# A change to a kernel

A Trainium2 kernel in Tile. Each change is traced through the code before it is run; then its result is given, and at the end why.

## The inputs

From the reference program:

~~~python
D_MODEL = 2048
BATCH = 1
SEQ = 256
DEPTH = 1
MEM_LEN = 256
DA_HEADS = 4
DA_HEAD_DIM = 128
DA_V_DIM = 2 * DA_HEAD_DIM
RET_HEADS = 4
RET_QK_DIM = 128
RET_V_DIM = 256
MIX_WIDTH = DA_HEADS * DA_V_DIM + RET_HEADS * RET_V_DIM
COL_SIZES = (
    DA_HEADS * 2 * DA_HEAD_DIM,
    DA_HEADS * 2 * DA_HEAD_DIM,
    DA_HEADS * DA_V_DIM,
    RET_HEADS * RET_QK_DIM,
    RET_HEADS * RET_QK_DIM,
    RET_HEADS * RET_V_DIM,
    RET_HEADS * RET_V_DIM,
)
IN_COLS = sum(COL_SIZES)
XATTN_HEADS = 4
XATTN_HEAD_DIM = D_MODEL // XATTN_HEADS
D_FF = ((8 * D_MODEL + 3 * 256 - 1) // (3 * 256)) * 256
BLOCK = 128
CHUNK = 128
NORM_EPS = 1e-6
NEG_INF = -1e30
D_MIX = D_MODEL
GM_WIDTH = D_MIX // 2
LRU_WIDTH = D_MIX - GM_WIDTH
GM_HEADS = 8
GM_HEAD_DIM = GM_WIDTH // GM_HEADS
LRU_HEADS = 8
LRU_BLOCK = LRU_WIDTH // LRU_HEADS
LRU_CONV = 4
LRU_C = 8.0
FFN_MULT = 3
D_FF_2 = FFN_MULT * D_MODEL
FFN_CONV = 3
IN_COLS_2 = 2 * GM_WIDTH + 2 * LRU_WIDTH
RMS_EPS = 1e-6
def setup_inputs(seed=0):
    out = dict(first_inputs(seed))
    for name, value in second_inputs(seed + 1).items():
        if name != "x":
            out[name + "_2"] = value
    return out
def setup_inputs(seed=0):
    import zlib
    import numpy as np
    out = dict(_drawn_inputs(seed))
    spreads = {}
    factors = {'lambda_q1': 5.186,
     'da_subln_g': 4.008,
     'norm_x_g': 8.0,
     'norm_mem_g': 8.0,
     'norm_ffn_g': 3.709,
     'gm_v_g_2': 3.795,
     'gm_v_b_2': 21.742,
     'lru_ba_2': 26.86,
     'lru_bx_2': 8.0,
     'ffn_conv_b_2': 4.709}
    for name, (base, spread) in spreads.items():
        noise = np.random.default_rng([zlib.crc32(name.encode()), seed]).standard_normal(out[name].shape)
        drawn = base * np.exp(spread * noise) if base else spread * noise
        out[name] = __import__('jax').numpy.asarray(drawn.astype(out[name].dtype))
    for name, factor in factors.items():
        out[name] = (out[name] * factor).astype(out[name].dtype)
    return out
~~~

## The kernel

This version passes the check below. Parts that the changes do not touch are left out, as marked.

~~~python
import math
from contextlib import ExitStack
import concourse.bass as bass
import concourse.tile as tile
from concourse import mybir
from concourse._compat import with_exitstack
F32 = mybir.dt.float32
F32R = mybir.dt.float32r
I32 = mybir.dt.int32
AF = mybir.ActivationFunctionType
ALU = mybir.AluOpType
AX = mybir.AxisListType
PSUM = bass.MemoryType.PSUM
P = 128
S = 256
D = 2048
KT = D // P
EPS = 1e-6
LN_EPS = 1e-5
LOOKAHEAD = 4
TAIL = 5
_COLS = [
    ("norm_mix_g", 16), ("norm_x_g", 16), ("norm_mem_g", 16), ("norm_ffn_g", 16),
    ("norm_f_g", 16), ("norm1_g_2", 16), ("norm2_g_2", 16), ("final_g_2", 16),
    ("da_subln_g", 2), ("lru_conv_w_2", 32), ("lru_conv_b_2", 8), ("lru_ba_2", 8),
    ("lru_bx_2", 8), ("lru_lambda_2", 8), ("gm_out_g_2", 8), ("lru_out_g_2", 8),
    ("ffn_conv_w_2", 288), ("ffn_conv_b_2", 96),
# ... lines 28 to 30 left out
_OFF = {}
_n = 0
for _name, _w in _COLS:
    _OFF[_name] = _n
    _n += _w
NPAR = _n
@with_exitstack
def tile_kernel(ctx, tc, x, xT, mem, memT, par, alibi, rdecay, ident_d, bc_rows, gm_wsT,
                lru_wa, lru_wx, w_in_f, w_in_t, w_o, w_xq, w_xk, w_xv, w_xo, w_gate, w_up, w_down,
                w_in2_f, w_in2_t, w_out2, w_up2, w_down2, out):
    nc = tc.nc
    V, A, T, G = nc.vector, nc.scalar, nc.tensor, nc.gpsimd
    cpool = ctx.enter_context(tc.tile_pool(name="cpool", bufs=1))
    wraw = ctx.enter_context(tc.tile_pool(name="wraw", bufs=3))
    whi = ctx.enter_context(tc.tile_pool(name="whi", bufs=5))
    wlo = ctx.enter_context(tc.tile_pool(name="wlo", bufs=5))
    tpool = ctx.enter_context(tc.tile_pool(name="tpool", bufs=58))
    spool = ctx.enter_context(tc.tile_pool(name="spool", bufs=8))
    psg = ctx.enter_context(tc.tile_pool(name="psg", bufs=2, space=PSUM))
    pss = ctx.enter_context(tc.tile_pool(name="pss", bufs=4, space=PSUM))
    cnt = [0]
    def nm(s):
        cnt[0] += 1
        return f"{s}_{cnt[0]}"
    def ft():
        return tpool.tile([P, 2, S], F32, tag="t", name=nm("f"))
    def rt():
        return tpool.tile([P, 2, S], F32R, tag="t", name=nm("r"))
    def flat(f):
        return f.rearrange("p a b -> p (a b)")
    class Pair:
        def __init__(self, joined):
            self.t = [rt(), rt()]
            self.joined = joined
        def hi(self, k):
            return self.t[k][:, 0, :] if self.joined else self.t[0][:, k, :]
        def lo(self, k):
            return self.t[k][:, 1, :] if self.joined else self.t[1][:, k, :]
        def both(self, k):
            return flat(self.t[k])
        def fill(self, src, gcols=None):
            if gcols is None and not self.joined:
                split(self.t[0], self.t[1], src)
            else:
                for k in range(2):
                    split(self.hi(k), self.lo(k), src[:, k, :], None if gcols is None else gcols[k])
            return self
    def st(n=2):
        return spool.tile([P, 8], F32, tag="s", name=nm("s"), bufs=32)[:, :n]
    def sps():
        return pss.tile([P, 512], F32, tag="p", name=nm("pp"))
    pr = cpool.tile([P, NPAR], F32, name="pr")
    xt = cpool.tile([P, 2, D], F32, name="xt")
    ident = cpool.tile([P, P], F32, name="ident")
    ones = cpool.tile([P, P], F32, name="ones")
    nc.sync.dma_start(out=pr[:, 0:16], in_=par[:, 0:16])
    mhalf = cpool.tile([P, 2], F32, name="mhalf")
# ... lines 88 to 90 left out
    def col(name, i=0):
        o = _OFF[name] + i
        return pr[:, o:o + 1]
    def cols(name, i, n):
        o = _OFF[name] + i
        return pr[:, o:o + n]
    def split(hi, lo, src, gcol=None):
        if gcol is None:
            A.copy(hi, src)
            V.tensor_tensor(lo, src, hi.bitcast(F32), ALU.subtract)
        else:
            A.activation(hi, src, AF.Identity, scale=gcol)
            V.scalar_tensor_tensor(lo, src, gcol, hi.bitcast(F32), ALU.mult, ALU.subtract)
    def xpose_split(src, c, gcols=None, joined=False):
        pt = sps().rearrange("p (k s) -> p k s", k=2)
        for k in range(2):
            for t in range(2):
                T.transpose(pt[:, k, t * P:(t + 1) * P], src[t][:, c + k * P:c + (k + 1) * P], ident)
        return Pair(joined).fill(pt, gcols)
    def mm3(out, lh, rh, start, stop):
        T.matmul(out, lhsT=lh[0], rhs=rh[0], start=start, stop=False)
        T.matmul(out, lhsT=lh[0], rhs=rh[1], start=False, stop=False)
        T.matmul(out, lhsT=lh[1], rhs=rh[0], start=False, stop=stop)
    def rsqrt(v, n):
        y = st(n)
        G.tensor_tensor(y, v, mhalf[:, :n], ALU.pow)
        return y
    class Sq:
        def __init__(self, pieces):
            self.n = pieces
            self.acc = spool.tile([P, 2, 8], F32, tag="sq", name=nm("sq"), bufs=8)[:, :, :pieces]
        def add(self, t, i, ap):
            junk = spool.tile([P, 512], F32, tag="junk", name=nm("junk"), bufs=1)[:, :ap.shape[-1]]
            A.activation(junk, ap, AF.Square, accum_out=self.acc[:, t, i:i + 1])
        def mean(self, n):
            v = st()
            V.tensor_reduce(v, self.acc, AX.X, ALU.add)
            return v
        def rstd(self, n, eps=EPS):
            v = self.mean(n)
            V.tensor_scalar(v, v, 1.0 / n, eps, ALU.mult, ALU.add)
            return rsqrt(v, 2)
    def rows(c):
        d = flat(ft())[:, 0:S]
        for t in range(2):
            V.tensor_scalar(d[:, t * P:(t + 1) * P], ident, c[:, t:t + 1], None, ALU.mult)
        ps = sps()
        T.matmul(ps[:, 0:S], lhsT=ones, rhs=d, start=True, stop=True)
        r = spool.tile([P, S], F32, tag="rows", name=nm("rows"), bufs=3)
        A.copy(r, ps[:, 0:S])
        return r
    def bc2(r):
        return r.unsqueeze(1).to_broadcast([P, 2, S])
    seq = [(w_in_f, 0, u) for u in range(2)]
    for i in range(2):
        seq += [(w_in_f, g, u) for g in (2 * i, 2 * i + 1, 4 + 2 * i, 5 + 2 * i) for u in range(2)
                if g > 0]
        seq += [(w_in_t, i, u) for u in range(4)]
    seq += [(w_in_f, g, u) for g in range(8, 12) for u in range(2)]
    seq += [(w_in_t, g, u) for g in range(2, 6) for u in range(4)]
    seq += [(w_o, g, u) for g in range(4) for u in range(4)]
    seq += [(w_xk, g, u) for g in range(8) for u in range(2)]
    seq += [(w_xv, g, u) for g in range(4) for u in range(4)]
    seq += [(w_xq, g, u) for g in range(8) for u in range(2)]
    seq += [(w_xo, g, u) for g in range(4) for u in range(4)]
    for g0, g1 in [(0, 6), (6, 11)]:
        seq += [(w, g, u) for g in range(g0, g1) for w in (w_gate, w_up) for u in range(4)]
        seq += [(w_down, g, u) for g in range(4) for u in range(g0, g1)]
    seq += [(w_in2_t, 2 + g, u) for g in range(2) for u in range(4)]
    seq += [(w_in2_f, 4 + g, u) for g in range(4) for u in range(2)]
    seq += [(w_in2_f, g, u) for g in range(4) for u in range(2)]
    seq += [(w_in2_t, g, u) for g in range(2) for u in range(4)]
    seq += [(w_out2, g, u) for g in range(4) for u in range(4)]
    for i in range(2):
        seq += [(w_up2, g + o, u) for g in range(12 * i, 12 * i + 12) for o in (0, 24) for u in range(2)]
        seq += [(w_down2, g, u) for g in range(4) for u in range(6 * i, 6 * i + 6)]
    feed = []
    pos = [0, 0]
    raws, last = [], [None]
    def fetch():
        w, g, u = seq[pos[0]]
        raw = wraw.tile([P, 2048], F32, tag="w", name=nm("w"))
        n = 2 if pos[0] == 0 else 1
        for i in range(n):
            c = slice(2048 // n * i, 2048 // n * (i + 1))
            last[0] = nc.sync.dma_start(out=raw[:, c], in_=w[g, u][:, c])
        raws.append(raw)
        pos[0] += 1
    def push():
        w, g, u = seq[pos[1] // 2]
        h = pos[1] % 2
        if not raws:
            fetch()
        r = raws[0][:, 1024 * h:1024 * h + 1024]
        if h == 1:
            raws.pop(0)
        pos[1] += 1
        if pos[1] > 2 * len(seq) - TAIL:
            hi, lo = [flat(rt()) for _ in range(2)], [flat(rt()) for _ in range(2)]
            for k in range(2):
                split(hi[k], lo[k], r[:, 512 * k:512 * k + 512])
        else:
            hi = whi.tile([P, 1024], F32R, tag="h", name=nm("wh"))
            lo = wlo.tile([P, 1024], F32R, tag="l", name=nm("wl"))
            split(hi, lo, r)
        feed.append((w, g, u, h, hi, lo))
    def half(w, g, u, h, n):
        while pos[1] < 2 * len(seq) and len(feed) < 1 + LOOKAHEAD:
            push()
        w_, g_, u_, h_, hi, lo = feed.pop(0)
        assert w_ is w and (g_, u_, h_) == (g, u, h)
        if isinstance(hi, list):
            return hi, lo
        hi, lo = [t.rearrange("p (k n) -> p k n", n=n) for t in (hi, lo)]
        return [hi[:, k, :] for k in range(1024 // n)], [lo[:, k, :] for k in range(1024 // n)]
    bg = []
    def tick():
        for g in list(bg):
            try:
                next(g)
            except StopIteration:
                bg.remove(g)
    def spawn(gen, delay=0):
        def late():
            for _ in range(delay):
                yield
            yield from gen
        bg.append(late())
    def need(lst, i):
        while lst[i] is None:
            assert bg
            tick()
        return lst[i]
    def gemm_fm(wap, g, acts):
        ps = psg.tile([P, 2, 512], F32, tag="g", name=nm("pg"))
        nu = len(acts) // 4
        for u in range(nu):
            for h in range(2):
                hi, lo = half(wap, g, u, h, 256)
                ops = [need(acts, 4 * u + 2 * h + k // 2) for k in range(4)]
                begin, end = u == 0 and h == 0, u == nu - 1 and h == 1
                def full(m, k, stop):
                    T.matmul(ps[:, m, :], lhsT=hi[k][:, m * P:(m + 1) * P], rhs=ops[k].both(k % 2),
                             start=begin and k == 0, stop=stop, skip_group_check=True)
                def low(m, k):
                    T.matmul(ps[:, m, S:], lhsT=lo[k][:, m * P:(m + 1) * P], rhs=ops[k].hi(k % 2),
                             start=False, stop=False, skip_group_check=True)
                for m in range(2):
                    wide_first = begin or (m == 0 and not end)
                    if wide_first:
                        for k in range(4):
                            full(m, k, False)
                    for k in range(4):
                        low(m, k)
                    if not wide_first:
                        for k in range(4):
                            full(m, k, end and k == 3)
                tick()
        return ps
    def gemm_tm(wap, g, acts, k0=0, ps=None, tail=0):
        if ps is None:
            ps = psg.tile([P, 2, 512], F32, tag="g", name=nm("pg"))
            ps = [ps[:, 0, :], ps[:, 1, :]]
        nu = len(acts) // 2
        later = []
        for u in range(nu):
            for h in range(2):
                hi, lo = half(wap, g, k0 + u, h, 512)
                a = need(acts, 2 * u + h)
                def part(t, u=u, h=h, hi=hi, lo=lo, a=a):
                    tsl = slice(t * P, (t + 1) * P)
                    for k in range(2):
                        mm3(ps[t], (a.hi(k)[:, tsl], a.lo(k)[:, tsl]), (hi[k], lo[k]),
                            u == 0 and h == 0 and k == 0, u == nu - 1 and h == 1 and k == 1)
                part(0)
                if 2 * u + h < 2 * nu - tail:
                    part(1)
                else:
                    later.append(part)
                tick()
        if tail:
            return lambda: [f(1) for f in later]
        return ps
    def evac_fm(ps, r):
        f = ft()
        A.copy(f, ps[:, :, S:])
        V.tensor_tensor(f, ps[:, :, 0:S], f, ALU.add)
        V.tensor_tensor(f, f, bc2(need(r, 0)), ALU.mult)
        return f
    def evac_tm(ps, c, func=AF.Identity):
        res = []
        for t in range(2):
            f = flat(ft())
            A.activation(f, ps[t], func, scale=need(c, 0)[:, t:t + 1])
            res.append(f)
        return res
    def evac_split(ps, c):
        res = []
        for t in range(2):
            hi, lo = flat(rt()), flat(rt())
            split(hi, lo, ps[t], need(c, 0)[:, t:t + 1])
            res.append((hi, lo))
        return res
    def xs(t, g):
        return xt[:, t, 512 * g:512 * g + 512]
    xrow = [xt[:, 0, :], xt[:, 1, :]]
    def add_x(ps, g):
        for t in range(2):
            V.tensor_tensor(xs(t, g), xs(t, g), ps[t], ALU.add)
    def operands(g, acts, gcols):
        for p in range(2):
            c = 4 * g + 2 * p
            acts[2 * g + p] = xpose_split(xrow, P * c, [gcols[:, c + j:c + j + 1] for j in range(2)], True)
            yield
    def next_in(g, acts, sq, gcols, after=None):
        if acts is not None:
            for _ in operands(g, acts, gcols):
                pass
        for t in range(2):
            sq.add(t, g, xs(t, g))
        if after is not None:
            after(g)
        yield
    def stats(sq, rc, rr=None):
        rc[0] = sq.rstd(D)
        if rr is not None:
            yield
            rr[0] = rows(rc[0])
        yield
    def load(src, p):
        f = ft()
        nc.sync.dma_start(out=f, in_=src[:, 2 * p:2 * p + 2, :])
        return f
    def load_split(f, gname, p, sq):
        a = Pair(True).fill(f, [col(gname, 2 * p + j) for j in range(2)])
        s = ft()
        A.activation(s, f, AF.Square)
        if sq:
            G.tensor_tensor(sq[0], sq[0], s, ALU.add)
        else:
            sq.append(s)
        return a
    def col_stats(sq, n):
        tot = sps()
        for t in range(2):
            for j in range(2):
                T.matmul(tot[:, t:t + 1], lhsT=sq[:, j, t * P:(t + 1) * P],
                         rhs=ones[:, 0:1], start=(j == 0), stop=(j == 1))
        v = st()
        V.tensor_scalar(v, tot[:, 0:2], 1.0 / n, EPS, ALU.mult, ALU.add)
        return rsqrt(v, 2)
    fs, h_a, sq1 = [], [None] * 8, []
    def x_gen():
        n = 0
        for step in "LWLLSWLLS,SWLLS,SLS,SS":
            if step == "L":
                fs.append(load(xT, len(fs)))
            elif step == "W":
                fetch()
            elif step == "S":
                h_a[n] = load_split(fs[n], "norm_mix_g", n, sq1)
                n += 1
            else:
                yield
    spawn(x_gen())
    tick()
    nc.sync.dma_start(out=ident, in_=ident_d)
    nc.sync.dma_start(out=pr[:, 16:], in_=par[:, 16:])
    def big(src):
        a = [ft(), ft()]
        for i in range(2):
            nc.sync.dma_start(out=a[i], in_=src[:, 2 * i:2 * i + 2, :])
        return a
    ps_q = gemm_fm(w_in_f, 0, h_a)
    al = big(alibi)
    rs1c = [col_stats(sq1[0], D)]
    rs1 = [rows(rs1c[0])]
    lam_init = 0.8 - 0.6 * math.exp(-0.3 * 0)
    neglam = cpool.tile([P, 1], F32, name="neglam")
    gda = cpool.tile([P, 2], F32, name="gda")
    def lambda_gen():
        lp = st()
        V.tensor_tensor(lp, cols("lambda_q1", 0, 2), cols("lambda_k1", 0, 2), ALU.mult)
        V.tensor_scalar(gda, cols("da_subln_g", 0, 2), 1.0 - lam_init, None, ALU.mult)
        yield
        lps = sps()
        T.matmul(lps[:, 0:2], lhsT=ones, rhs=lp, start=True, stop=True)
        le = st()
        A.activation(le, lps[:, 0:2], AF.Exp)
# ... lines 380 to 389 left out
        sq = Sq(1)
# ... lines 391 to 399 left out
    def parts(pair, sl):
        return [w[:, sl] for w in pair]
    def split_new(src):
        hi, lo = (flat(rt())[:, :src.shape[-1]] for _ in range(2))
        split(hi, lo, src)
        return hi, lo
# ... lines 406 to 459 left out
    def ret_scores(h, q, k):
        ps = sps()
        mm3(ps[:, 0:S], parts(k, slice(0, P)), q, True, True)
        mm3(ps[:, S:S + P], parts(k, slice(P, S)), parts(q, slice(P, S)), True, True)
        f = flat(ft())[:, 0:3 * P]
        V.tensor_tensor(f[:, 0:S], ps[:, 0:S], rd[h // 2][:, h % 2, :], ALU.mult)
        V.tensor_tensor(f[:, S:S + P], ps[:, S:S + P], rd[h // 2][:, h % 2, 0:P], ALU.mult)
        pT = split_new(f)
        rp[h] = pT
        yield
    def ret_av(h, v):
        ro[h] = av_stage(rp[h], v, (h % 2) * 256)
        yield
    def ret_gate(h, sr):
        for t in range(2):
            V.tensor_tensor(ro[h][:, t, :], ro[h][:, t, :], sr[t][:, 256 * (h % 2):256 * (h % 2) + 256],
                            ALU.mult)
        yield
        mixed[4 + h] = xpose_split([ro[h][:, 0, :], ro[h][:, 1, :]], 0)
        yield
# ... lines 480 to 500 left out
    def mem_gen():
# ... lines 502 to 504 left out
        for p in range(KT // 2):
            hm_a[p] = load_split(fm[p], "norm_mem_g", p, sqm)
            if p + 2 < KT // 2:
                fm.append(load(memT, p + 2))
            yield
        yield
# ... lines 511 to 514 left out
        yield
    spawn(mem_gen(), 2)
    sqx = Sq(4)
    hx_a = [None] * 8
    rsxc, rsx = [None], [None]
    for g in range(4):
        add_x(gemm_tm(w_o, g, mixed), g)
        spawn(next_in(g, None, sqx, None), 1)
    def chain(gens):
        for g in gens:
            yield from g
    xk = []
    for g in range(8):
        ps = gemm_fm(w_xk, g, hm_a)
        if g == 1:
            spawn(stats(sqx, rsxc, rsx))
        xk.append(Pair(False).fill(evac_fm(ps, rsm)))
    xv = []
    for g in range(4):
        if g == 3:
            spawn(chain([operands(i, hx_a, cols("norm_x_g", 0, 16)) for i in range(4)]))
        xv.append(evac_split(gemm_tm(w_xv, g, hm_a), rsmc))
    xo = [None] * 8
    def x_head(g, q, k, v):
        ps = sps().rearrange("p (t k) -> p t k", t=2)
        for t in range(2):
            for m in range(4):
                a, b = q[m // 2], k[m // 2]
                mm3(ps[:, t, :], parts((a.hi(m % 2), a.lo(m % 2)), slice(t * P, (t + 1) * P)),
                    (b.hi(m % 2), b.lo(m % 2)), m == 0, m == 3)
        mx = st()
        V.tensor_reduce(mx, ps, AX.X, ALU.max)
        V.tensor_scalar(mx, mx, -(512 ** -0.5), None, ALU.mult)
        sm = st()
        e = ft()
        for t in range(2):
            A.activation(e[:, t, :], ps[:, t, :], AF.Exp, bias=mx[:, t:t + 1], scale=512 ** -0.5,
                         accum_out=sm[:, t:t + 1])
        yield
# ... lines 554 to 557 left out
        yield
        pt = sps().rearrange("p (k q) -> p k q", k=2)
        for kt in range(2):
            for t in range(2):
                T.transpose(pt[:, kt, t * P:(t + 1) * P], e[:, t, kt * P:(kt + 1) * P], ident)
        pT = Pair(False).fill(pt)
        yield
        for mp in range(2):
            po = sps().rearrange("p (m q) -> p m q", m=2)
            for m in range(2):
                c = (2 * mp + m) * P
                for kt in range(2):
                    mm3(po[:, m, :], parts(v[kt], slice(c, c + P)), (pT.hi(kt), pT.lo(kt)),
                        kt == 0, kt == 1)
            xo[2 * g + mp] = Pair(False).fill(po)
            yield
    for g in range(4):
        xq = [Pair(False).fill(evac_fm(gemm_fm(w_xq, 2 * g + j, hx_a), rsx)) for j in range(2)]
        spawn(x_head(g, xq, xk[2 * g:2 * g + 2], xv[g]), 1)
    sqf = Sq(4)
    hf_a = [None] * 8
    rsf = [None]
    for g in range(4):
        add_x(gemm_tm(w_xo, g, xo), g)
        spawn(next_in(g, hf_a, sqf, cols("norm_ffn_g", 0, 16)), 1)
    gg = cpool.tile([P, 16], F32, name="gg")
    V.tensor_tensor(gg, cols("norm_f_g", 0, 16), cols("norm1_g_2", 0, 16), ALU.mult)
    sq_f, sq_1 = Sq(4), Sq(4)
    h2_a = [None] * 8
    def ffn_pairs(s, acts, i):
        for p in range(2):
            acts[i + p] = xpose_split(s, 256 * p)
        yield
    def second_norm(g):
        gf = flat(ft())
        nc.sync.dma_start(out=gf, in_=bc_rows[g].partition_broadcast(P))
        for t in range(2):
            V.tensor_tensor(xs(t, g), xs(t, g), gf, ALU.mult)
            sq_1.add(t, g, xs(t, g))
    for g0, g1 in [(0, 6), (6, 11)]:
        acts = [None] * (2 * (g1 - g0))
        for g in range(g0, g1):
            ps = gemm_tm(w_gate, g, hf_a)
            if g == 0:
                rsf[0] = sqf.rstd(D)
            s = evac_tm(ps, rsf, AF.Silu)
            ps = gemm_tm(w_up, g, hf_a)
            for t in range(2):
                V.scalar_tensor_tensor(s[t], ps[t], rsf[0][:, t:t + 1], s[t], ALU.mult, ALU.mult)
            spawn(ffn_pairs(s, acts, 2 * (g - g0)))
        for g in range(4):
            add_x(gemm_tm(w_down, g, acts, g0), g)
            if g0 > 0:
                spawn(next_in(g, h2_a, sq_f, gg, second_norm), 1)
    def tok(ins):
        tc.stamp_issue_order_token(ins.ins, "tables")
        return ins
    rfc, r1c, r1r = [None], [None], [None]
    def x_norms():
# ... lines 617 to 630 left out
    c8 = cpool.tile([P, 2, 8], F32, name="c8")
    def softplus():
        lam = cols("lru_lambda_2", 0, 8)
        nl, ea, s_, q_, pz = st(8), st(8), st(8), st(8), st(8)
        V.tensor_scalar(nl, lam, -1.0, None, ALU.mult)
# ... lines 636 to 654 left out
    def v_norm(t):
# ... lines 656 to 658 left out
        for g in range(2):
            V.tensor_scalar(vg[t][g], vg[t][g], nmu, None, ALU.add)
            junk = spool.tile([P, 512], F32, tag="junk", name=nm("junk"), bufs=1)
# ... lines 662 to 672 left out
        for g in range(2):
            ps = sps()
            for h in range(4):
                hs = slice(h * P, (h + 1) * P)
                T.matmul(ps[:, hs], lhsT=ws[g][:, hs], rhs=vg[t][g][:, hs], start=True, stop=True)
            for h in range(4):
                hs = slice(h * P, (h + 1) * P)
                V.tensor_scalar(vg[t][g][:, hs], ps[:, hs], col("gm_bs_2", 4 * g + h), None, ALU.add)
            yield
    ws = [flat(f) for f in big(gm_wsT)]
    for f in ws:
        f3 = f.rearrange("p (h t) -> p h t", t=P)
# ... lines 685 to 688 left out
        ps = gemm_tm(w_in2_t, 2 + g, h2_a)
# ... lines 690 to 718 left out
        r_, i_ = ft(), ft()
# ... lines 720 to 804 left out
        ps = gemm_tm(w_in2_t, g, h2_a)
# ... lines 806 to 818 left out
    def conv3(z, c0):
        y = ft()
        for j in range(2):
            c = c0 + j
            A.activation(y[:, j, :], z[:, j, :], AF.Identity, scale=col("ffn_conv_w_2", 192 + c),
                         bias=col("ffn_conv_b_2", c))
            for d in range(1, 3):
                V.scalar_tensor_tensor(y[:, j, d:], z[:, j, :S - d], col("ffn_conv_w_2", 96 * (2 - d) + c),
                                       y[:, j, d:], ALU.mult, ALU.add)
        return y
    sq_o = Sq(4)
    for hf in range(2):
        acts = []
        for g in range(12 * hf, 12 * hf + 12):
            ps = gemm_fm(w_up2, g, h3_a)
            if g == 0:
                spawn(stats(sq3, r3c, r3))
            gate = conv3(evac_fm(ps, r3), 2 * g)
            A.activation(gate, gate, AF.Gelu_apprx_tanh)
            val = conv3(evac_fm(gemm_fm(w_up2, 24 + g, h3_a), r3), 48 + 2 * g)
            V.tensor_tensor(gate, gate, val, ALU.mult)
            acts.append(Pair(False).fill(gate))
        if hf == 0:
            for g in range(4):
                add_x(gemm_tm(w_down2, g, acts), g)
    gf = []
    for g in range(4):
        f = flat(ft())
        nc.sync.dma_start(out=f, in_=bc_rows[4 + g].partition_broadcast(P))
        gf.append(f)
    for g in range(3):
        add_x(gemm_tm(w_down2, g, acts, 6), g)
        for t in range(2):
            sq_o.add(t, g, xs(t, g))
            V.tensor_tensor(xs(t, g), xs(t, g), gf[g], ALU.mult)
    ps = [sps(), sps()]
    second = gemm_tm(w_down2, 3, acts, 6, ps, TAIL)
    for t in range(2):
        if t == 1:
# ... lines 858 to 864 left out
        for g in range(4):
            if g == 3:
                V.scalar_tensor_tensor(xs(t, g), xs(t, g), rc, gf[g], ALU.mult, ALU.mult)
            elif g == 1:
                V.tensor_scalar(xs(t, g), xs(t, g), rc, None, ALU.mult)
            else:
                A.activation(xs(t, g), xs(t, g), AF.Identity, scale=rc)
            nc.sync.dma_start(out=out[t][:, 512 * g:512 * g + 512], in_=xs(t, g))
def _shape_constants():
    import numpy as np
    p = np.arange(P, dtype=np.float64)[:, None]
    al = np.zeros((P, 4, S), np.float32)
    rd = np.zeros((P, 4, S), np.float32)
    j = np.arange(S, dtype=np.float64)[None, :]
    for h in range(4):
        slope = 2.0 ** (-8.0 * (h + 1) / 4)
        dist = P + p - j
        al[:, h, :] = np.where(dist >= 0, -slope * dist, -1e30)
        lg = float(np.float32(np.log(1.0 - 2.0 ** (-5.0 - h))))
        rd[:, h, :] = np.where(j >= p, np.exp(lg * np.maximum(j - p, 0)) * 128 ** -0.5, 0.0)
    return al, rd, np.eye(P, dtype=np.float32)
def kernel(**inputs):
    import numpy as np
    import concourse.bacc as _bacc
    from concourse.bass_utils import run_bass_kernel_spmd as _run
    inp = {k: np.asarray(v) for k, v in inputs.items()}
    def fmaj(a):
        return np.ascontiguousarray(a.T.reshape(-1, P, a.shape[0]).transpose(1, 0, 2))
    def wtile(w, n):
        K, N = w.shape
        kts = 2048 // n
        b = w.reshape(K // (P * kts), kts, P, N // n, n).transpose(3, 0, 2, 1, 4)
        return np.ascontiguousarray(b).reshape(N // n, K // (P * kts), P, 2048)
    par = np.concatenate(
        [inp[n].reshape(-1, P).T.reshape(P, w) for n, w in _COLS], axis=1)
    al, rd, eye = _shape_constants()
    w1 = inp["w_in"][0]
    w2 = inp["w_in_2"][0]
    arrays = {
        "x": inp["x"].reshape(2, P, D),
        "xT": fmaj(inp["x"][0]),
        "mem": inp["mem"].reshape(2, P, D),
        "memT": fmaj(inp["mem"][0]),
        "par": np.ascontiguousarray(par),
        "alibi": al,
        "rdecay": rd,
        "ident": eye,
        "bc_rows": np.concatenate([inp[n].reshape(-1, 512) for n in
                                   ("norm_f_g", "final_g_2", "gm_v_g_2", "gm_v_b_2")], axis=0),
        "gm_wsT": np.ascontiguousarray(inp["gm_ws_2"][0].transpose(2, 0, 1)).reshape(P, 4, S),
        "lru_wa": np.ascontiguousarray(inp["lru_wa_2"][0].transpose(1, 0, 2)).reshape(P, 4, S),
        "lru_wx": np.ascontiguousarray(inp["lru_wx_2"][0].transpose(1, 0, 2)).reshape(P, 4, S),
        "w_in_f": wtile(np.concatenate([w1[:, 0:2048], w1[:, 3072:4096]], axis=1), 256),
        "w_in_t": wtile(np.concatenate([w1[:, 2048:3072], w1[:, 4096:6144]], axis=1), 512),
        "w_o": wtile(inp["w_o"][0], 512),
        "w_xq": wtile(inp["w_xq"][0], 256),
        "w_xk": wtile(inp["w_xk"][0], 256),
        "w_xv": wtile(inp["w_xv"][0], 512),
        "w_xo": wtile(inp["w_xo"][0], 512),
        "w_gate": wtile(inp["w_gate"][0], 512),
        "w_up": wtile(inp["w_up"][0], 512),
        "w_down": wtile(inp["w_down"][0], 512),
        "w_in2_f": wtile(w2[:, 2048:4096], 256),
        "w_in2_t": wtile(w2[:, 0:2048], 512),
        "w_out2": wtile(np.concatenate([inp["w_out_2"][0][1024:], inp["w_out_2"][0][:1024]], axis=0), 512),
        "w_up2": wtile(inp["ffn_w_up_2"][0], 256),
        "w_down2": wtile(inp["ffn_w_down_2"][0], 512),
    }
    nc = _bacc.Bacc("TRN2", target_bir_lowering=False, num_devices=1)
    feed, args = {}, []
    for n, a in arrays.items():
        feed[f"in_{n}_dram"] = a
        args.append(nc.dram_tensor(f"in_{n}_dram", a.shape, mybir.dt.from_np(a.dtype), kind="ExternalInput").ap())
    args.append(nc.dram_tensor("out_0_dram", (2, P, D), F32, kind="ExternalOutput").ap())
    with tile.TileContext(nc, schedule_with_timeline_sim=True) as tc:
        tile_kernel(tc, *args)
    r = _run(nc, [feed], core_ids=[0])
    return np.asarray(r.results[0]["out_0_dram"]).reshape(1, S, D)
~~~

## The check

Each version is built for the chip and then run in the instruction-level simulator with its race detector on. The run must end, and the outputs must be finite and agree with the reference within bounds. A version can fail by a data race, a semaphore race, a deadlock, NaN or inf, wrong values, a read of memory that it has not written, or a refusal by the build. The simulator fills memory that was never written with NaN and refuses most reads of bytes that still belong to an earlier tile. Tile gives a tile its slot at its first write; tiles of one tag take their slots in the order in which the code first writes them, while other ready work may be reordered; a deadlock over slots is found when the kernel is built.

## Change 1, to the kernel above

~~~diff
--- before.py
+++ after.py
@@ -18,6 +18,8 @@
 EPS = 1e-6
 LN_EPS = 1e-5
 LOOKAHEAD = 4
+PARTS = [(0, 4), (4, 8), (8, 11)]
+KINDS = "NSNSNSNN"
 TAIL = 5
 _COLS = [
     ("norm_mix_g", 16), ("norm_x_g", 16), ("norm_mem_g", 16), ("norm_ffn_g", 16),
@@ -36,17 +38,18 @@
 NPAR = _n
 @with_exitstack
 def tile_kernel(ctx, tc, x, xT, mem, memT, par, alibi, rdecay, ident_d, bc_rows, gm_wsT,
-                lru_wa, lru_wx, w_in_f, w_in_t, w_o, w_xq, w_xk, w_xv, w_xo, w_gate, w_up, w_down,
+                lru_wa, lru_wx, w_in_f, w_in_t, w_o, w_xq, w_xk, w_xv, w_xo, w_gu, w_down,
                 w_in2_f, w_in2_t, w_out2, w_up2, w_down2, out):
     nc = tc.nc
     V, A, T, G = nc.vector, nc.scalar, nc.tensor, nc.gpsimd
     cpool = ctx.enter_context(tc.tile_pool(name="cpool", bufs=1))
     wraw = ctx.enter_context(tc.tile_pool(name="wraw", bufs=3))
-    whi = ctx.enter_context(tc.tile_pool(name="whi", bufs=5))
-    wlo = ctx.enter_context(tc.tile_pool(name="wlo", bufs=5))
-    tpool = ctx.enter_context(tc.tile_pool(name="tpool", bufs=58))
+    wsum = ctx.enter_context(tc.tile_pool(name="wsum", bufs=2))
+    whi = ctx.enter_context(tc.tile_pool(name="whi", bufs=6))
+    wlo = ctx.enter_context(tc.tile_pool(name="wlo", bufs=6))
+    tpool = ctx.enter_context(tc.tile_pool(name="tpool", bufs=50))
     spool = ctx.enter_context(tc.tile_pool(name="spool", bufs=8))
-    psg = ctx.enter_context(tc.tile_pool(name="psg", bufs=2, space=PSUM))
+    psg = ctx.enter_context(tc.tile_pool(name="psg", bufs=4, space=PSUM))
     pss = ctx.enter_context(tc.tile_pool(name="pss", bufs=4, space=PSUM))
     cnt = [0]
     def nm(s):
@@ -75,8 +78,42 @@
                 for k in range(2):
                     split(self.hi(k), self.lo(k), src[:, k, :], None if gcols is None else gcols[k])
             return self
+    class Quad:
+        def __init__(self, kind, src, gcols=None):
+            f = ft()
+            for k in range(2):
+                if gcols is not None:
+                    A.activation(f[:, k, :], src[:, k, :], AF.Identity, scale=gcols[k])
+            if gcols is None:
+                A.copy(f, src)
+            self.raw = [rt(), rt()]
+            split(self.raw[0], self.raw[1], f)
+            A1, A2 = f[:, :, 0:P], f[:, :, P:]
+            e = ft()
+            if kind == "N":
+                x = rt()
+                V.tensor_tensor(e[:, :, 0:P], A1, A2, ALU.subtract)
+                split(x[:, :, 0:P], x[:, :, P:], e[:, :, 0:P])
+                self.x = [x[:, :, 0:P], x[:, :, P:]]
+            else:
+                b = e.rearrange("p a (b n) -> p (a b) n", b=2)
+                V.tensor_tensor(b[:, 0, :], A2[:, 0, :], A2[:, 1, :], ALU.add)
+                V.tensor_tensor(b[:, 2, :], A2[:, 0, :], A1[:, 0, :], ALU.subtract)
+                V.tensor_tensor(b[:, 1, :], A1[:, 0, :], b[:, 0, :], ALU.subtract)
+                V.tensor_tensor(b[:, 3, :], A1[:, 1, :], b[:, 1, :], ALU.add)
+                x = [rt(), rt()]
+                split(x[0], x[1], e)
+                self.x = [t.rearrange("p a (b n) -> p (a b) n", b=2) for t in x]
+        def blk(self, k, t):
+            return [r[:, k, t * P:(t + 1) * P] for r in self.raw]
+        def diff(self, k):
+            return [r[:, k, :] for r in self.x]
+        def sums(self, i):
+            return [r[:, i, :] for r in self.x]
     def st(n=2):
         return spool.tile([P, 8], F32, tag="s", name=nm("s"), bufs=32)[:, :n]
+    def gps():
+        return psg.tile([P, 512], F32, tag="g", name=nm("pg"))
     def sps():
         return pss.tile([P, 512], F32, tag="p", name=nm("pp"))
     pr = cpool.tile([P, NPAR], F32, name="pr")
@@ -101,11 +138,13 @@
         else:
             A.activation(hi, src, AF.Identity, scale=gcol)
             V.scalar_tensor_tensor(lo, src, gcol, hi.bitcast(F32), ALU.mult, ALU.subtract)
-    def xpose_split(src, c, gcols=None, joined=False):
+    def xpose_split(src, c, gcols=None, joined=False, quad=None):
         pt = sps().rearrange("p (k s) -> p k s", k=2)
         for k in range(2):
             for t in range(2):
                 T.transpose(pt[:, k, t * P:(t + 1) * P], src[t][:, c + k * P:c + (k + 1) * P], ident)
+        if quad is not None:
+            return Quad(quad, pt, gcols)
         return Pair(joined).fill(pt, gcols)
     def mm3(out, lh, rh, start, stop):
         T.matmul(out, lhsT=lh[0], rhs=rh[0], start=start, stop=False)
@@ -153,8 +192,8 @@
     seq += [(w_xv, g, u) for g in range(4) for u in range(4)]
     seq += [(w_xq, g, u) for g in range(8) for u in range(2)]
     seq += [(w_xo, g, u) for g in range(4) for u in range(4)]
-    for g0, g1 in [(0, 6), (6, 11)]:
-        seq += [(w, g, u) for g in range(g0, g1) for w in (w_gate, w_up) for u in range(4)]
+    for g0, g1 in PARTS:
+        seq += [(w_gu, g, u) for g in range(g0, g1) for u in range(8)]
         seq += [(w_down, g, u) for g in range(4) for u in range(g0, g1)]
     seq += [(w_in2_t, 2 + g, u) for g in range(2) for u in range(4)]
     seq += [(w_in2_f, 4 + g, u) for g in range(4) for u in range(2)]
@@ -166,7 +205,10 @@
         seq += [(w_down2, g, u) for g in range(4) for u in range(6 * i, 6 * i + 6)]
     feed = []
     pos = [0, 0]
-    raws, last = [], [None]
+    def kind(w, u):
+        return KINDS[u] if w is w_gu else "N"
+    pieces = [(w, g, u, i) for w, g, u in seq for i in ((0, 1) if kind(w, u) == "N" else "acbd")]
+    raws, last, sums = [], [None], {}
     def fetch():
         w, g, u = seq[pos[0]]
         raw = wraw.tile([P, 2048], F32, tag="w", name=nm("w"))
@@ -177,32 +219,44 @@
         raws.append(raw)
         pos[0] += 1
     def push():
-        w, g, u = seq[pos[1] // 2]
-        h = pos[1] % 2
+        w, g, u, i = pieces[pos[1]]
         if not raws:
             fetch()
-        r = raws[0][:, 1024 * h:1024 * h + 1024]
-        if h == 1:
+        raw = raws[0]
+        if i in (1, "d"):
             raws.pop(0)
         pos[1] += 1
-        if pos[1] > 2 * len(seq) - TAIL:
+        if pos[1] > len(pieces) - TAIL:
             hi, lo = [flat(rt()) for _ in range(2)], [flat(rt()) for _ in range(2)]
             for k in range(2):
-                split(hi[k], lo[k], r[:, 512 * k:512 * k + 512])
+                split(hi[k], lo[k], raw[:, 1024 * i + 512 * k:1024 * i + 512 * k + 512])
         else:
             hi = whi.tile([P, 1024], F32R, tag="h", name=nm("wh"))
             lo = wlo.tile([P, 1024], F32R, tag="l", name=nm("wl"))
-            split(hi, lo, r)
-        feed.append((w, g, u, h, hi, lo))
-    def half(w, g, u, h, n):
-        while pos[1] < 2 * len(seq) and len(feed) < 1 + LOOKAHEAD:
+            b = raw.rearrange("p (b n) -> p b n", n=512)
+            if i == "a":
+                sums["b"] = wsum.tile([P, 2, 512], F32, tag="t", name=nm("wt"))
+                V.tensor_tensor(sums["b"], b[:, 3:4, :].to_broadcast([P, 2, 512]), b[:, 0:3:2, :], ALU.subtract)
+            if i == "c":
+                d = sums["d"] = wsum.tile([P, 2, 512], F32, tag="t", name=nm("wt"))
+                V.tensor_tensor(d[:, 0, :], sums["b"][:, 0, :], b[:, 2, :], ALU.subtract)
+                V.tensor_tensor(d[:, 1, :], d[:, 0, :], b[:, 1, :], ALU.add)
+                hi, lo = hi[:, 0:512], lo[:, 0:512]
+            if i in ("b", "d"):
+                src = sums.pop(i).rearrange("p b n -> p (b n)")
+            else:
+                src = raw[:, {0: slice(0, 1024), 1: slice(1024, 2048), "a": slice(0, 1024),
+                              "c": slice(1024, 1536)}[i]]
+            split(hi, lo, src)
+        feed.append((w, g, u, i, hi, lo))
+    def half(w, g, u, i, n):
+        while pos[1] < len(pieces) and len(feed) < 1 + LOOKAHEAD:
             push()
-        w_, g_, u_, h_, hi, lo = feed.pop(0)
-        assert w_ is w and (g_, u_, h_) == (g, u, h)
+        w_, g_, u_, i_, hi, lo = feed.pop(0)
+        assert w_ is w and (g_, u_, i_) == (g, u, i)
         if isinstance(hi, list):
             return hi, lo
-        hi, lo = [t.rearrange("p (k n) -> p k n", n=n) for t in (hi, lo)]
-        return [hi[:, k, :] for k in range(1024 // n)], [lo[:, k, :] for k in range(1024 // n)]
+        return [[t[:, k * n:(k + 1) * n] for k in range(t.shape[-1] // n)] for t in (hi, lo)]
     bg = []
     def tick():
         for g in list(bg):
@@ -222,7 +276,7 @@
             tick()
         return lst[i]
     def gemm_fm(wap, g, acts):
-        ps = psg.tile([P, 2, 512], F32, tag="g", name=nm("pg"))
+        ps = [gps(), gps()]
         nu = len(acts) // 4
         for u in range(nu):
             for h in range(2):
@@ -230,10 +284,10 @@
                 ops = [need(acts, 4 * u + 2 * h + k // 2) for k in range(4)]
                 begin, end = u == 0 and h == 0, u == nu - 1 and h == 1
                 def full(m, k, stop):
-                    T.matmul(ps[:, m, :], lhsT=hi[k][:, m * P:(m + 1) * P], rhs=ops[k].both(k % 2),
+                    T.matmul(ps[m], lhsT=hi[k][:, m * P:(m + 1) * P], rhs=ops[k].both(k % 2),
                              start=begin and k == 0, stop=stop, skip_group_check=True)
                 def low(m, k):
-                    T.matmul(ps[:, m, S:], lhsT=lo[k][:, m * P:(m + 1) * P], rhs=ops[k].hi(k % 2),
+                    T.matmul(ps[m][:, S:], lhsT=lo[k][:, m * P:(m + 1) * P], rhs=ops[k].hi(k % 2),
                              start=False, stop=False, skip_group_check=True)
                 for m in range(2):
                     wide_first = begin or (m == 0 and not end)
@@ -249,8 +303,7 @@
         return ps
     def gemm_tm(wap, g, acts, k0=0, ps=None, tail=0):
         if ps is None:
-            ps = psg.tile([P, 2, 512], F32, tag="g", name=nm("pg"))
-            ps = [ps[:, 0, :], ps[:, 1, :]]
+            ps = [gps(), gps()]
         nu = len(acts) // 2
         later = []
         for u in range(nu):
@@ -271,10 +324,46 @@
         if tail:
             return lambda: [f(1) for f in later]
         return ps
+    def gemm_q(wap, g, acts, sums_done):
+        M = [None] * 8
+        n = len(acts)
+        ks = [kind(wap, u) for u in range(n)]
+        total = {m: sum(1 if k == "S" else 2 if m in (2, 3, 4, 5) else 0 for k in ks) for m in range(1, 8)}
+        done = [0] * 8
+        def prod(m, a, b):
+            if M[m] is None:
+                M[m] = gps() if m in (2, 3, 4, 5) else sps()
+            done[m] += 1
+            mm3(M[m], a, b, done[m] == 1, done[m] == total[m])
+        for u in range(n):
+            a = need(acts, u)
+            if ks[u] == "N":
+                plan = [(0, [(2, 0, 0, 0), (2, 0, 1, 1), (4, 1, 0, 0), (4, 1, 1, 1)]),
+                        (1, [(5, 1, 1, 0), (5, 1, 0, 1), (3, "D", 1, 0), (3, "D", 0, 1)])]
+                for i, ops in plan:
+                    hi, lo = half(wap, g, u, i, 512)
+                    for m, t, k, b in ops:
+                        prod(m, a.diff(k) if t == "D" else a.blk(k, t), (hi[b], lo[b]))
+                    tick()
+            else:
+                plan = [("a", [(1, a.blk(0, 0), 0), (2, a.blk(1, 0), 1)]),
+                        ("c", [(3, a.sums(3), 0)]),
+                        ("b", [(5, a.sums(0), 0), (7, a.sums(2), 1)]),
+                        ("d", [(6, a.sums(1), 0), (4, a.blk(1, 1), 1)])]
+                for i, ops in plan:
+                    hi, lo = half(wap, g, u, i, 512)
+                    for m, x, b in ops:
+                        prod(m, x, (hi[b], lo[b]))
+                    if i in "cd":
+                        tick()
+                if "S" not in ks[u + 1:]:
+                    sums_done(M)
+        return M
     def evac_fm(ps, r):
         f = ft()
-        A.copy(f, ps[:, :, S:])
-        V.tensor_tensor(f, ps[:, :, 0:S], f, ALU.add)
+        for m in range(2):
+            A.copy(f[:, m, :], ps[m][:, S:])
+            V.tensor_tensor(f[:, m, :], ps[m][:, 0:S], f[:, m, :], ALU.add)
         V.tensor_tensor(f, f, bc2(need(r, 0)), ALU.mult)
         return f
     def evac_tm(ps, c, func=AF.Identity):
@@ -297,14 +386,15 @@
     def add_x(ps, g):
         for t in range(2):
             V.tensor_tensor(xs(t, g), xs(t, g), ps[t], ALU.add)
-    def operands(g, acts, gcols):
+    def operands(g, acts, gcols, kinds=None):
         for p in range(2):
             c = 4 * g + 2 * p
-            acts[2 * g + p] = xpose_split(xrow, P * c, [gcols[:, c + j:c + j + 1] for j in range(2)], True)
-            yield
-    def next_in(g, acts, sq, gcols, after=None):
+            acts[2 * g + p] = xpose_split(xrow, P * c, [gcols[:, c + j:c + j + 1] for j in range(2)], True,
+                                          None if kinds is None else kinds[2 * g + p])
+            yield
+    def next_in(g, acts, sq, gcols, after=None, kinds=None):
         if acts is not None:
-            for _ in operands(g, acts, gcols):
+            for _ in operands(g, acts, gcols, kinds):
                 pass
         for t in range(2):
             sq.add(t, g, xs(t, g))
@@ -579,7 +669,7 @@
     rsf = [None]
     for g in range(4):
         add_x(gemm_tm(w_xo, g, xo), g)
-        spawn(next_in(g, hf_a, sqf, cols("norm_ffn_g", 0, 16)), 1)
+        spawn(next_in(g, hf_a, sqf, cols("norm_ffn_g", 0, 16), None, KINDS), 1)
     gg = cpool.tile([P, 16], F32, name="gg")
     V.tensor_tensor(gg, cols("norm_f_g", 0, 16), cols("norm1_g_2", 0, 16), ALU.mult)
     sq_f, sq_1 = Sq(4), Sq(4)
@@ -587,23 +677,35 @@
     def ffn_pairs(s, acts, i):
         for p in range(2):
             acts[i + p] = xpose_split(s, 256 * p)
-        yield
+            yield
     def second_norm(g):
         gf = flat(ft())
         nc.sync.dma_start(out=gf, in_=bc_rows[g].partition_broadcast(P))
         for t in range(2):
             V.tensor_tensor(xs(t, g), xs(t, g), gf, ALU.mult)
             sq_1.add(t, g, xs(t, g))
-    for g0, g1 in [(0, 6), (6, 11)]:
+    for g0, g1 in PARTS:
         acts = [None] * (2 * (g1 - g0))
         for g in range(g0, g1):
-            ps = gemm_tm(w_gate, g, hf_a)
+            m, u2, u3 = flat(ft()), flat(ft()), flat(ft())
+            def early(M):
+                A.copy(m, M[1])
+                V.tensor_tensor(u2, M[6], m, ALU.add)
+                V.tensor_tensor(u3, M[7], u2, ALU.add)
+            M = gemm_q(w_gu, g, hf_a, early)
             if g == 0:
                 rsf[0] = sqf.rstd(D)
-            s = evac_tm(ps, rsf, AF.Silu)
-            ps = gemm_tm(w_up, g, hf_a)
-            for t in range(2):
-                V.scalar_tensor_tensor(s[t], ps[t], rsf[0][:, t:t + 1], s[t], ALU.mult, ALU.mult)
+            r = [rsf[0][:, t:t + 1] for t in range(2)]
+            s = [flat(ft()), flat(ft())]
+            V.tensor_tensor(s[0], M[2], m, ALU.add)
+            A.activation(s[0], s[0], AF.Silu, scale=r[0])
+            V.tensor_tensor(s[1], M[4], u3, ALU.add)
+            A.activation(s[1], s[1], AF.Silu, scale=r[1])
+            V.tensor_tensor(u2, M[5], u2, ALU.add)
+            V.tensor_tensor(u3, M[5], u3, ALU.add)
+            V.tensor_tensor(u2, M[3], u2, ALU.add)
+            V.scalar_tensor_tensor(s[0], u2, r[0], s[0], ALU.mult, ALU.mult)
+            V.scalar_tensor_tensor(s[1], u3, r[1], s[1], ALU.mult, ALU.mult)
             spawn(ffn_pairs(s, acts, 2 * (g - g0)))
         for g in range(4):
             add_x(gemm_tm(w_down, g, acts, g0), g)
@@ -895,6 +997,12 @@
         kts = 2048 // n
         b = w.reshape(K // (P * kts), kts, P, N // n, n).transpose(3, 0, 2, 1, 4)
         return np.ascontiguousarray(b).reshape(N // n, K // (P * kts), P, 2048)
+    def wquad(a, b):
+        def blocks(w):
+            return w.reshape(-1, 2, P, w.shape[1] // 512, 512).transpose(3, 0, 2, 1, 4)
+        a, b = blocks(a), blocks(b)
+        q = np.concatenate([a, b[:, :, :, ::-1]], axis=3)
+        return np.ascontiguousarray(q).reshape(q.shape[0], q.shape[1], P, 2048)
     par = np.concatenate(
         [inp[n].reshape(-1, P).T.reshape(P, w) for n, w in _COLS], axis=1)
     al, rd, eye = _shape_constants()
@@ -921,8 +1029,7 @@
         "w_xk": wtile(inp["w_xk"][0], 256),
         "w_xv": wtile(inp["w_xv"][0], 512),
         "w_xo": wtile(inp["w_xo"][0], 512),
-        "w_gate": wtile(inp["w_gate"][0], 512),
-        "w_up": wtile(inp["w_up"][0], 512),
+        "w_gu": wquad(inp["w_gate"][0], inp["w_up"][0]),
         "w_down": wtile(inp["w_down"][0], 512),
         "w_in2_f": wtile(w2[:, 2048:4096], 256),
         "w_in2_t": wtile(w2[:, 0:2048], 512),
~~~

### Trace

1. The diff in order.
 - PARTS and KINDS constants; `w_gate`/`w_up` become `w_gu`.
 - Pools: new `wsum` bufs 2, `whi`/`wlo` 5 to 6, `tpool` 58 to 50, `psg` 2 to 4.
 - Class `Quad` (tag "t" tiles), `gps()` (tag "g", one bank), and a `quad` argument in `xpose_split`.
 - `seq` order; `pieces`, `push`, `half` with piece names 0, 1, a, c, b, d.
 - `gemm_fm`/`gemm_tm` take two one-bank tiles; new `gemm_q`; `evac_fm` goes per m.
 - `operands`/`next_in` pass kinds; `ffn_pairs` yields per pair; the FFN body recombines M1 to M7.
 - Host: `wquad` packs gate and up blocks.

2. Space. `wraw` is unchanged. The other changed pools held 5·4 + 5·4 + 58·2 = 156 KiB per partition. Now they hold `wsum` 2·4 = 8, `whi` 24, `wlo` 24 and `tpool` 100, again 156 KiB. SBUF growth is zero. PSUM was 2·2 + 4 = 8 banks and is now 4 + 4 = 8, which equals the eight banks per partition that the Trainium skill's PSUM page gives.

3. Is the block algebra right? `wquad` gives b0=G0, b1=G1, b2=U1, b3=U0, because `b[:, :, :, ::-1]` swaps the up pair. `sums["b"]` = [U0−G0, U0−U1]. `d[0]` = U0−G0−U1 and `d[1]` = d0+G1. On the activation side, block 0 = A20+A21, block 2 = A20−A10, block 1 = A10−block 0, and block 3 = A11'+block 1, where A11' is token half 0 with k 1. These are Winograd's sums, with both factors of M6 and M7 negated, and M4 carrying the negated product. The gate for tokens 0 is M2+M1. For tokens 1 it is M4+u3 with u3=M7+M6+M1. The up parts are M5+u2+M3 and M5+u3. All four match.

4. N pieces. M2 takes A_t0·G0 and A_t0k1·G1; M4 takes the same for t=1. M5 takes t=1 with U1 (k=1) and U0 (k=0). M3 takes the difference with the same U. M5+M3 then gives token half 0, and M5 alone gives half 1. The values agree.

5. Start and stop flags. KINDS has S at u=1, 3, 5 and N at five places. `total` for m=2..5 is 3+10=13; for m=1, 6, 7 it is 3. M2 gets two products at u=0, one at u=1, and reaches 13 at u=7. M1 reaches 3 at u=5, where `"S" not in ks[u+1:]` calls `early` once. Each M has its own bank, so no `first_mm` clears another's bits.

6. Weight pieces. For S the order is "acbd". The raw is popped at d, its last read being in c. `wsum`: b is written at a, read at c and b; d is written at c, read at d. Two slots cover this. Piece c writes only `hi[:, 0:512]`, and `half` slices from that view's own shape, so one 512-wide operand results and the unwritten upper half is never read. `feed` holds five and `whi` has six. The last five pieces belong to `w_down2`, where `i` is an integer, so `1024 * i` is valid.

7. Does the "p" tag jam with M1, M6 and M7 held? Three of four slots are held from u=1 to u=5. `ffn_pairs` from the previous group takes its two transposes at the two ticks of u=0, before M1. The last `next_in` has delay 1 and runs whole on the second tick of u=0, also before M1. One slot would remain anyway. No cycle here.

8. `gps` holds M2, M4, M5 and M3, exactly four, in first-write order at u=0. The next group's M2 waits for the Vector read in `V.tensor_tensor(s[0], M[2], m, ALU.add)`, which depends only on finished matmuls. This closes.

9. `tpool` in the FFN. An N quad keeps 2+1 tiles and an S quad 2+2, so `hf_a` keeps 5·3+3·4 = 27. In a four-group part, acts reach 8 pairs = 16, giving 43. Before the last group's pairs: 27+12+m,u2,u3,s0,s1 = 44. While those pairs are made, 43+2 = 45. This fits 50. `w_xo`, `xo` holds 16 while `hf_a` grows to 21, and temporaries f and e bring 39; `hf_a` reaches 27 after the last read of `xo`.

10. `tpool` was cut from 58 for every phase, so does cross-attention still fit? Each tile of tag "t" is [P,2,256] F32, 2 KiB. `xk.append(Pair(False).fill(...))` for 8 groups keeps 8·2 = 16 tiles. `evac_split` writes `hi, lo = flat(rt()), flat(rt())` for two t, so `xv` keeps 4·4 = 16. `hx_a` holds 8 joined pairs = 16.

11. The run through that phase. At the start of `w_xv` g=3: `hm_a` 16, `xk` 16, `xv` 12, total 44. The chain of `operands` makes one `hx_a` pair per tick, and the `hm_a` pair just used has had its last reader, so the level stays about 44. Transient f tiles do not remain. After `evac_split` of g=3: `xk` 16 + `xv` 16 + `hx_a` 16 = 48.

12. Can any of the 48 be released before the first `xq`? `xk` and `xv` are read only by `x_head`, spawned after both `xq` of a head are made. All `hx_a` pairs are operands of every `gemm_fm(w_xq, 0..7, hx_a)`, so they remain until group 7. `need` forces all eight to exist before group 0 ends. The left-out lines of `x_head` come later and cannot release them.

13. First `xq`, j=0. `evac_fm`: `f = ft()` with the write `A.copy(f[:, m, :], ...)` takes slot 49. `Pair(False).fill` calls `split(self.t[0], self.t[1], src)`. `A.copy(hi, src)` takes slot 50. `V.tensor_tensor(lo, src, hi.bitcast(F32), ALU.subtract)` needs slot 51 for `lo`. It also reads f, so f cannot be freed before this instruction runs; hi is held for the head. With 58 slots this point used 51 and passed; with 50 there is no slot.

14. Does reordering rescue it? Tiles of the tag get first writes in code order, so `hx_a`, `xk` and `xv` precede `lo`. Freeing `hx_a` needs the later `w_xq` groups. Their PSUM results cannot all evacuate, since each evacuation needs a later "t" tile. Freeing `xk[0]` needs `x_head(0)`, which needs this same `lo`. The wait closes on itself.

15. Weighing. The new Winograd path, its flags, banks and weight staging hold on the printed lines. The slot demand of 51 against 50 in the untouched cross-attention code occurs on every schedule, and slot deadlocks are found at build time, before any value is computed. The forecast is a deadlock over `tpool` slots at the first query pair.

Verdict before the run: it deadlocks (chance of passing: 4 in 100).

### Result

The version deadlocked.

~~~text
DeadlockException: Deadlock detected!
Tile r_926_4896 (needed by I-4990, InstTensorTensor from kernel.py::137) is waiting for a slot of tag 't' of pool 'tpool' (bufs=50); all of that tag's slots are held by f_939_4983, r_684_3529, r_685_3530, r_699_3625, r_700_3626, r_719_3733, r_720_3734, r_734_3829, r_735_3830, r_749_3925, r_750_3926, r_764_4021, r_765_4022, r_779_4117, r_780_4118, r_794_4213, r_795_4214, r_819_4361, r_820_4362, r_821_4365, r_822_4366, r_845_4507, r_846_4508, r_847_4511, r_848_4512, r_871_4653, r_872_4654, r_873_4657, r_874_4658, r_881_4686, r_882_4687, r_886_4713, r_887_4714, r_892_4742, r_893_4743, r_897_4769, [cut]
Tile pg_980_5230 (needed by I-5238, InstMatmult from kernel.py::287) is waiting for a slot of tag 'g' of pool 'psg' (bufs=4); all of that tag's slots are held by pg_942_4993, pg_943_4994, pg_957_5089, pg_958_5090.
Tile wh_994_5310 (needed by I-5312, InstTensorCopy from kernel.py::136) is waiting for a slot of tag 'h' of pool 'whi' (bufs=6); all of that tag's slots are held by wh_960_5093, wh_962_5113, wh_969_5167, wh_972_5191, wh_983_5234, wh_988_5271.
Tile w_1026_5503 (needed by I-5504, InstDMACopy from kernel.py::218) is waiting for a slot of tag 'w' of pool 'wraw' (bufs=3); all of that tag's slots are held by w_1003_5362, w_1012_5436, w_993_5308.
If the tiles on a line above must be live at the same time, raise bufs= for their tag or give some of them another tag.
  line 1046, in kernel: with tile.TileContext(nc, schedule_with_timeline_sim=True) as tc:
~~~

## Trying a fix

Step 13 found it: with `bufs=50`, `r_926_4896`, the `lo` written at kernel.py::137, needs a fifty-first `tpool` slot. The holder list is cut. The second pair raises demand to 53; taking the spare `whi` and `wlo` buffers funds 54 without new space.

~~~diff
--- before.py
+++ after.py
@@ -46,7 +46,7 @@
     wraw = ctx.enter_context(tc.tile_pool(name="wraw", bufs=3))
     wsum = ctx.enter_context(tc.tile_pool(name="wsum", bufs=2))
-    whi = ctx.enter_context(tc.tile_pool(name="whi", bufs=6))
-    wlo = ctx.enter_context(tc.tile_pool(name="wlo", bufs=6))
-    tpool = ctx.enter_context(tc.tile_pool(name="tpool", bufs=50))
+    whi = ctx.enter_context(tc.tile_pool(name="whi", bufs=5))
+    wlo = ctx.enter_context(tc.tile_pool(name="wlo", bufs=5))
+    tpool = ctx.enter_context(tc.tile_pool(name="tpool", bufs=54))
     spool = ctx.enter_context(tc.tile_pool(name="spool", bufs=8))
     psg = ctx.enter_context(tc.tile_pool(name="psg", bufs=4, space=PSUM))
~~~

The first query pair leaves 50 tiles held; the second adds f, `hi` and `lo`, 53 in all. Scores then release eight tiles, so 54 suffices there. Space stays 8 + 20 + 20 + 108 = 156 KiB. Five weight buffers cover four queued pieces and one in use. The remaining risk is a left-out phase of the second layer that needs 55 to 58 slots, or a fault in the new products that the deadlock hid. Chance of passing: 79 in 100.

The patched version gave wrong values.

~~~text
output 0 (1, 256, 2048): relative error 2.474e-02 (under 2e-2 is asked for); farthest at (0, 209, 1295): 1.301828145980835 for 1.4489864110946655
~~~

### A second try, on top of the first

The run shows that the first fault is gone: the build and the whole simulation finish. Another fault that it hid now shows. `PARTS` has three entries, `(0, 4)`, `(4, 8)` and `(8, 11)`, yet `if g0 > 0:` still stands for the last part. It holds for `g0` 4 and 8. After part two, `next_in` calls `second_norm`, which multiplies `xs(t, g)` by the `norm_f_g` row before part three is added. After part three it multiplies again. The residual sum carries that gain twice and the third part's output once, and `sq_1` comes from it. `sq_f` and `h2_a` are overwritten, but from this wrong `xs`. The repair must name the last part alone. The old pair of parts satisfied the test only once, so the `PARTS` line set it off.

~~~diff
--- before.py
+++ after.py
@@ -710,5 +710,5 @@
         for g in range(4):
             add_x(gemm_tm(w_down, g, acts, g0), g)
-            if g0 > 0:
+            if g0 == PARTS[-1][0]:
                 spawn(next_in(g, h2_a, sq_f, gg, second_norm), 1)
     def tok(ins):
~~~

The condition holds only for `g0` 8, so every down product is in `xs` before its squares, transposes and the single multiplication by `norm_f_g`. Recounting the seven products, their signs and the totals 13 and 3 finds no other slip. Fewer tiles are made, since the premature `h2_a` pairs vanish, so 54 slots stay enough. What remains is rounding from the block sums, amplified by later layers, which is small beside the bound. Chance of passing: 93 in 100.

The patched version passed the check.

The run confirms that 54 slots serve every phase and that, once only the last part triggers `second_norm`, the values agree with the reference within bounds; it was not run on a chip. The patch cures both faults. It gives up the spare sixth `whi` and `wlo` buffers and keeps the block products and the three parts. The five-buffer and 54-slot lines were never tested apart.

## Why change 1 failed

The rule that decides the deadlock is the one stated under The check: a tile takes its slot at its first write, in code order within a tag. So the first write of a later tile of the tag cannot pass one that waits, and work that would free slots is stuck when it depends on either. Other ready work may still go ahead. 58 slots protected the untouched cross-attention lines in the passing kernel.

The second fault is one of values. A step that must follow a finished sum has to be tied to the last part. `if g0 > 0:` named the last part only while there were two. A multiplication in place is not repeatable: a second pass over `xs(t, g)` applies the gain again, while an overwritten `h2_a` pair or `Sq` column would merely be replaced.

On a chip. The build stops while the instructions are being ordered, so no program exists and nothing reaches a chip.

The trace in hindsight. The forecast was right. Steps 10 to 14 decided it and hold. The first result settled the slot doubt only. The later runs went through the block algebra and the flags, and the patched version passed with both unchanged. The FFN phase ran there with 54 slots, so the fit in 50 of step 9 was not run. The trace passed over the unchanged `if g0 > 0:`. Step 1 lists `PARTS`, but no step asks which unedited conditions relied on there being two parts, and step 15 weighs the new path as sound. That line gave the wrong values once the deadlock was gone.

To carry over. When a change cuts the `bufs` of a shared tag to pay for new tiles, recount the tiles live in phases it does not edit, here `xk`, `xv` and `hx_a` at the first query pair, plus the evacuation temporaries. When it changes how many parts a loop has, reread each unedited condition on the loop's bounds, here `if g0 > 0:`.
